# A change to a kernel

A Trainium2 kernel in Tile for eight cores. Each change is traced through the code before it is run; then its result is given, and at the end why.

## The inputs

From the reference program:

~~~python
D_MODEL = 1024
BATCH = 1
SEQ = 512
DEPTH = 1
CHUNK = 64
N_META = 16
LEAD = CHUNK - N_META
Q_BLOCK = 128
FOX_HEADS = 8
FOX_HEAD_DIM = 64
FOX_WIDTH = FOX_HEADS * FOX_HEAD_DIM
GDN_HEADS = 8
GDN_KEY_DIM = 128
GDN_VAL_DIM = 128
GDN_K_WIDTH = GDN_HEADS * GDN_KEY_DIM
GDN_V_WIDTH = GDN_HEADS * GDN_VAL_DIM
GDN_CONV_CH = 2 * GDN_K_WIDTH + GDN_V_WIDTH
CONV_WIDTH = 4
D_FF = ((8 * D_MODEL + 3 * 256 - 1) // (3 * 256)) * 256
IN_SPLIT_SIZES = (FOX_WIDTH, FOX_WIDTH, FOX_WIDTH, FOX_HEADS,
                  GDN_K_WIDTH, GDN_K_WIDTH, GDN_V_WIDTH,
                  GDN_HEADS, GDN_HEADS, GDN_V_WIDTH,
                  D_MODEL, D_MODEL)
IN_WIDTH = sum(IN_SPLIT_SIZES)
ALPHA = (2.0 * DEPTH) ** 0.25
BETA = (8.0 * DEPTH) ** -0.25
LN_EPS = 1e-5
NORM_EPS = 1e-6
kernel_name = 'hybrid_fox_gdn_deepnorm_block'
_drawn_inputs = setup_float32
def setup_float32(seed: int = 0) -> dict:
    key = jax.random.key(0)
    ks = jax.random.split(key, 20)
    def nrm(k, shape, scale):
        return jax.random.normal(k, shape, jnp.float32) * scale
    dt = jnp.exp(jax.random.uniform(ks[8], (DEPTH, GDN_HEADS), jnp.float32,
                                    minval=float(np.log(1e-3)), maxval=float(np.log(1e-1))))
    return {
        'x': nrm(ks[0], (BATCH, SEQ, D_MODEL), 1.0),
        'meta_tokens': nrm(ks[1], (N_META, D_MODEL), 1.0),
        'ln_in_g': 1.0 + nrm(ks[2], (D_MODEL,), 0.02),
        'ln_in_b': nrm(ks[3], (D_MODEL,), 0.02),
        'w_in': nrm(ks[4], (DEPTH, D_MODEL, IN_WIDTH), D_MODEL ** -0.5),
        'b_f': 3.0 + nrm(ks[5], (DEPTH, FOX_HEADS), 0.1),
        'conv_w': nrm(ks[6], (DEPTH, CONV_WIDTH, GDN_CONV_CH), CONV_WIDTH ** -0.5),
        'a_log': jnp.log(jax.random.uniform(ks[7], (DEPTH, GDN_HEADS), jnp.float32, minval=1.0, maxval=16.0)),
        'dt_bias': dt + jnp.log(-jnp.expm1(-dt)),
        'gdn_norm_w': 1.0 + nrm(ks[9], (DEPTH, GDN_VAL_DIM), 0.02),
        'w_out_a': nrm(ks[10], (DEPTH, FOX_WIDTH, D_MODEL), FOX_WIDTH ** -0.5),
        'w_out_b': nrm(ks[11], (DEPTH, GDN_V_WIDTH, D_MODEL), GDN_V_WIDTH ** -0.5),
        'w_o': nrm(ks[12], (DEPTH, D_MODEL, D_MODEL), D_MODEL ** -0.5 * BETA),
        'ln1_g': 1.0 + nrm(ks[13], (DEPTH, D_MODEL), 0.02),
        'ln1_b': nrm(ks[14], (DEPTH, D_MODEL), 0.02),
        'w_gate': nrm(ks[15], (DEPTH, D_MODEL, D_FF), D_MODEL ** -0.5),
        'w_up': nrm(ks[16], (DEPTH, D_MODEL, D_FF), D_MODEL ** -0.5),
        'w_down': nrm(ks[17], (DEPTH, D_FF, D_MODEL), D_FF ** -0.5 * BETA),
        'ln2_g': 1.0 + nrm(ks[18], (DEPTH, D_MODEL), 0.02),
        'ln2_b': nrm(ks[19], (DEPTH, D_MODEL), 0.02),
    }
def setup_float32(seed=0):
    import zlib
    import numpy as np
    out = dict(_drawn_inputs(seed))
    spreads = {}
    factors = {'b_f': 64.0,
     'gdn_norm_w': 24.609,
     'ln1_b': 2.744,
     'ln2_g': 24.606,
     'ln2_b': 24.093,
     'w_out_a': 5.759}
    for name, (base, spread) in spreads.items():
        noise = np.random.default_rng([zlib.crc32(name.encode()), seed]).standard_normal(out[name].shape)
        drawn = base * np.exp(spread * noise) if base else spread * noise
        out[name] = __import__('jax').numpy.asarray(drawn.astype(out[name].dtype))
    for name, factor in factors.items():
        out[name] = (out[name] * factor).astype(out[name].dtype)
    return out
def setup_inputs():
    return {k: jnp.asarray(v).astype(jnp.bfloat16) for k, v in setup_float32(0).items()}
~~~

## The kernel

This version passes the check below.

~~~python
import numpy as np
import ml_dtypes
import concourse.bass as bass
from concourse import mybir
BF = mybir.dt.bfloat16
F32 = mybir.dt.float32
AF = mybir.ActivationFunctionType
OP = mybir.AluOpType
AX = mybir.AxisListType
ALPHA = 2.0 ** 0.25
LN_EPS = 1e-5
NORM_EPS = 1e-6
LN2 = float(np.log(2.0))
D = 1024
DFF = 2816
COL = dict(qa=0, ka=512, va=1024, fa=1536, gb=1544, ab=4616, bb=4624, zb=4632, ga=5656, gbt=6680)
GROUPS = [(0, 3, 112, 384), (3, 5, 384, 640)]
FB = [(0, 128), (128, 128), (256, 96)]
C8 = ("core_a", "core_b", "hbm")
def input_shard_spec():
    return {"w_gate": (None, None, C8), "w_up": (None, None, C8), "w_down": (None, C8, None)}
def _consts():
    p = np.arange(128)
    ident = np.eye(128)
    lstrict = (p[:, None] > p[None, :]).astype(np.float64)
    j = p[:, None]
    i = p[None, :]
    m_d = ((i > j) & (i // 16 == j // 16)).astype(np.float64)
    m_o = ((i > j) & (i // 16 != j // 16)).astype(np.float64)
    neg = np.where(i > j, -1e30, 0.0)
    ones = np.ones((128, 128))
    uext = (p[:, None] <= np.arange(640)[None, :]).astype(np.float64)
    return np.concatenate([ident, lstrict, m_d, m_o, neg, ones, uext], axis=1)
def kernel(tc, ins, outs):
    nc = tc.nc
    out = outs[0]
    G8 = [list(range(8))]
    v, s, pe, gp, sy = nc.vector, nc.scalar, nc.tensor, nc.gpsimd, nc.sync
    w_in = ins["w_in"][0]
    cst_np = _consts()
    cst_d = nc.inline_tensor(cst_np.astype(ml_dtypes.bfloat16), name="cst_d")
    a2 = np.kron(np.ones((2, 2)), np.eye(64)) / 2
    a4 = np.kron(np.ones((4, 4)), np.eye(32)) / 4
    avg_np = np.concatenate([a2, a4], axis=1)
    avg_d = nc.inline_tensor(avg_np.astype(np.float32), name="avg_d")
    import contextlib
    es = contextlib.ExitStack()
    with es:
        cp = es.enter_context(tc.tile_pool(name="cp", bufs=1))
        sp = es.enter_context(tc.tile_pool(name="sp", bufs=1))
        pp = es.enter_context(tc.tile_pool(name="pp", bufs=2, space=bass.MemoryType.PSUM))
        pb = es.enter_context(tc.tile_pool(name="pb", bufs=1, space=bass.MemoryType.PSUM))
        def S(name, shape, dt=BF, bufs=None, tag=None):
            return sp.tile(shape, dt, name=name, tag=tag or name, **({} if bufs is None else dict(bufs=bufs)))
        def PS(shape, dt=F32, q="M"):
            return pp.tile(shape, dt, name="ps" + q, tag=q, bufs=1 if q in "MG" else 2)
        xt = [S(f"x{c}", [128, 1024]) for c in range(5)]
        cst = cp.tile([128, cst_np.shape[1]], BF, name="cst")
        hnT = S("hnT", [128, 8, 640])
        nhalf = cp.tile([128, 8], F32, name="nhalf")
        idpad = cp.tile([128, 512], BF, name="idpad")
        v.memset(idpad[:, 128:512], 0.0)
        v.memset(xt[0][96:112, :], 0.0)
        v.memset(nhalf[:], -0.5)
        epsc = cp.tile([128, 3], F32, name="epsc")
        v.memset(epsc[:], 0.0)
        v.memset(epsc[:, 1:2], LN_EPS / ALPHA ** 2)
        v.memset(hnT[:, :, 0:112], 0.0)
        def loadx(eng, c):
            eng.dma_start(out=xt[c][:], in_=ins["x"][0, 128 * (c - 1):128 * c, :])
        s.dma_start(out=xt[0][112:128, :], in_=ins["meta_tokens"][:, :])
        loadx(sy, 1)
        s.dma_start(out=cst[:, 0:128], in_=cst_d[:, 0:128])
        loadx(sy, 2)
        loadx(s, 3)
        loadx(sy, 4)
        dummy = S("dummy", [128, 1], F32)
        s.activation(out=dummy[:], in_=nhalf[:, 0:1], func=AF.Exp)
        cv = [S(f"cv{jj}", [128, 640]) for jj in range(3)]
        qT = S("qT", [128, 640])
        kT = S("kT", [128, 640])
        P2 = [S(f"P{n}", [128, 640]) for n in range(2)]
        rows = cp.tile([28, 128], BF, name="rows")
        gp.memset(qT[64:128, :], 0.0)
        gp.memset(kT[64:128, :], 0.0)
        for n, nm in enumerate(("ln_in_g", "ln_in_b")):
            gp.dma_start(out=rows[8 * n:8 * n + 8, :], in_=ins[nm][:].rearrange("(k p) -> k p", p=128))
        for t in cv + P2:
            gp.memset(t[:, 0:112], 0.0)
        ident = cst[:, 0:128]
        gp.tensor_copy(out=idpad[:, 0:128], in_=ident)
        lstrict = cst[:, 128:256]
        m_d = cst[:, 256:384]
        m_o = cst[:, 384:512]
        negm = cst[:, 512:640]
        ones = cst[:, 640:768]
        uext = cst[:, 768:1408]
        def warm(n, after=None, w=384):
            pw = pb.tile([128, 1024], F32, name="pw", tag="big")
            with tc.issue_after(after) if after is not None else contextlib.nullcontext():
                for _ in range(n):
                    r = pe.matmul(pw[:, 0:w], idpad[:, 128:256], idpad[:, 128:128 + w], start=True, stop=True)
            return r.ins
        pid_sy = sy.partition_id()
        for jj in range(3):
            sy.dma_start(out=rows[16 + 4 * jj:20 + 4 * jj, :],
                         in_=ins["conv_w"][0, :, 1024 * jj:1024 * jj + 1024][:, bass.ds(pid_sy * 128, 128)])
        wfab = cp.tile([128, 8, 3], BF, name="wfab")
        par = cp.tile([128, 3], BF, name="par")
        wqkv = cp.tile([128, 8, 384], BF, name="wqkv")
        def wslice(col, width, pid):
            return w_in[:, COL[col]:COL[col] + 8 * width][:, bass.ds(pid * width, width)].rearrange("(k p) c -> p k c", p=128)
        def load_qkv(jj):
            sy.dma_start(out=wqkv[:, :, 128 * jj:128 * jj + 128],
                         in_=w_in[:, 1544 + 1024 * jj:2568 + 1024 * jj][:, bass.ds(pid_sy * 128, 128)].rearrange("(k p) c -> p k c", p=128))
        load_qkv(1)
        for n, nm in enumerate(("fa", "ab", "bb")):
            sy.dma_start(out=wfab[:, :, n:n + 1],
                         in_=w_in[:, COL[nm]:COL[nm] + 8][:, bass.ds(pid_sy, 1)].rearrange("(k p) c -> p k c", p=128))
        for n, nm in enumerate(("b_f", "dt_bias", "a_log")):
            sy.dma_start(out=par[:, n:n + 1], in_=ins[nm][:, bass.ds(pid_sy, 1)].partition_broadcast(128).rearrange("p a b -> p (a b)"))
        load_qkv(2)
        load_qkv(0)
        sy.dma_start(out=cst[:, 128:768], in_=cst_d[:, 128:768])
        sy.dma_start(out=cst[:, 768:1408], in_=cst_d[:, 768:1408])
        wvz = cp.tile([128, 8, 192], BF, name="wvz")
        sy.dma_start(out=wvz[:, :, 64:192], in_=wslice("zb", 128, pid_sy))
        sy.dma_start(out=wvz[:, :, 0:64], in_=wslice("va", 64, pid_sy))
        wqk = cp.tile([128, 8, 128], BF, name="wqk")
        sy.dma_start(out=wqk[:, :, 0:64], in_=wslice("qa", 64, pid_sy))
        sy.dma_start(out=wqk[:, :, 64:128], in_=wslice("ka", 64, pid_sy))
        gnw = cp.tile([128, 128], BF, name="gnw")
        sy.dma_start(out=gnw[:], in_=ins["gdn_norm_w"][0:1, :].partition_broadcast(128).rearrange("p a b -> p (a b)"))
        def wchunk(nm, view, shape, tag=None, bufs=1):
            t = cp.tile([128] + list(shape), BF, name="w_" + nm, tag=tag or "w_" + nm, bufs=bufs)
            sy.dma_start(out=t[:], in_=view)
            return t
        def rowsw(ap, r0, n):
            return ap[r0:r0 + n * 128, :].rearrange("(k p) c -> p k c", p=128)
        def gate_chunk(n):
            return wchunk(f"g{n}", w_in[:, COL["ga"] + 512 * n:COL["ga"] + 512 * n + 512].rearrange("(k p) c -> p k c", p=128), (8, 512), tag="wgate", bufs=2)
        wgate = [gate_chunk(0), gate_chunk(1)]
        woa = wchunk("oa", rowsw(ins["w_out_a"][0], 0, 4), (4, 1024))
        wob = cp.tile([128, 8, 1024], BF, name="wob", tag="wob")
        for n in range(2):
            sy.dma_start(out=wob[:, 4 * n:4 * n + 4, :], in_=rowsw(ins["w_out_b"][0], 512 * n, 4))
        wo = [wchunk(f"o{n}", rowsw(ins["w_o"][0], 512 * n, 4), (4, 1024)) for n in range(2)]
        wgu = cp.tile([128, 8, 704], BF, name="wgu")
        sy.dma_start(out=wgu[:, :, 0:352], in_=ins["w_gate"][0].rearrange("(k p) c -> p k c", p=128))
        sy.dma_start(out=wgu[:, :, 352:704], in_=ins["w_up"][0].rearrange("(k p) c -> p k c", p=128))
        wd = cp.tile([128, 3, 1024], BF, name="wd")
        sy.dma_start(out=wd[:, 0:2, :], in_=ins["w_down"][0][0:256, :].rearrange("(k p) c -> p k c", p=128))
        sy.dma_start(out=wd[0:96, 2, :], in_=ins["w_down"][0][256:352, :])
        ln1g = cp.tile([128, 512], BF, name="ln1g")
        for h in range(2):
            sy.dma_start(out=ln1g[64 * h:64 * h + 64, :],
                         in_=ins["ln1_g"][0:1, 512 * h:512 * h + 512].partition_broadcast(64).rearrange("p a b -> p (a b)"))
        b1row = cp.tile([1, 1024], BF, name="b1row")
        sy.dma_start(out=b1row[:], in_=ins["ln1_b"][0:1, :])
        avg = cp.tile([128, 256], F32, name="avg")
        sy.dma_start(out=avg[:], in_=avg_d[:, :])
        ln2g = cp.tile([128, 256], BF, name="ln2g")
        ln2b = cp.tile([128, 256], BF, name="ln2b")
        for t, nm in ((ln2g, "ln2_g"), (ln2b, "ln2_b")):
            for h in range(4):
                sy.dma_start(out=t[32 * h:32 * h + 32, :],
                             in_=ins[nm][0:1, 256 * h:256 * h + 256].partition_broadcast(32).rearrange("p a b -> p (a b)"))
        wgate += [gate_chunk(2), gate_chunk(3)]
        mvs = [S(f"mv{c}", [128, 5], F32) for c in range(5)]
        def stats(c):
            r0 = 96 if c == 0 else 0
            m = mvs[c][r0:128, :]
            x = xt[c][r0:128, :]
            if c in (0, 4):
                junk = S("junk", [128, 1024], tag="sg0")
                s.activation(out=junk[r0:128, :], in_=x, func=AF.Copy, scale=-1.0 / 1024.0, accum_out=m[:, 4:5])
                s.activation(out=junk[r0:128, :], in_=x, func=AF.Square, bias=m[:, 4:5], accum_out=m[:, 1:2])
                return
            st = S(f"st{c}", [128, 2, 6], F32)
            for hh in range(2):
                v.bn_stats(out=st[r0:128, hh, :], in_=x[:, 512 * hh:512 * hh + 512])
            v.bn_aggr(out=m[:, 0:2], in_=st[r0:128].rearrange("p a b -> p (a b)"))
            v.tensor_scalar(out=m[:, 2:3], in0=m[:, 1:2], scalar1=LN_EPS, scalar2=None, op0=OP.add)
            return gp.tensor_tensor(out=m[:, 3:4], in0=m[:, 2:3], in1=nhalf[:, 0:1], op=OP.pow)
        def norm(c):
            r0 = 96 if c == 0 else 0
            m = mvs[c][r0:128, :]
            x = xt[c][r0:128, :]
            if c in (0, 4):
                v.tensor_scalar(out=x, in0=x, scalar1=m[:, 4:5], scalar2=m[:, 3:4], op0=OP.add, op1=OP.mult)
            else:
                v.tensor_scalar(out=x, in0=x, scalar1=m[:, 0:1], scalar2=m[:, 3:4], op0=OP.subtract, op1=OP.mult)
        def to_feature_major(gi, k):
            t0, t1, c0, c1 = GROUPS[gi]
            pst = PS([128, 384], BF, q="BMBG"[k % 4])
            for c in range(t0, t1):
                r0 = 96 if c == 0 else 0
                pe.transpose(pst[:, 128 * (c - t0) + r0:128 * (c - t0) + 128], xt[c][r0:128, 128 * k:128 * k + 128], ident[r0:128, r0:128])
            src = pst[:, c0 - 128 * t0:c1 - 128 * t0]
            if k in ((0, 2, 3, 5, 6), (1, 4, 7))[gi]:
                s.activation(out=hnT[:, k, c0:c1], in_=src, func=AF.Identity, scale=rc[:, k:k + 1], bias=rc[:, 8 + k:9 + k])
            else:
                v.tensor_scalar(out=hnT[:, k, c0:c1], in0=src, scalar1=rc[:, k:k + 1], scalar2=rc[:, 8 + k:9 + k], op0=OP.mult, op1=OP.add)
        ET = mybir.EngineType
        rc = cp.tile([128, 28], F32, name="rc")
        diag = [[cp.tile([128, 128], BF, name=f"dg{jj}{i}") for i in range(4)] for jj in range(3)]
        def dg(jj, i):
            return gp.tensor_scalar(out=diag[jj][i][:], in0=ident, scalar1=rc[:, 16 + 4 * jj + i:17 + 4 * jj + i], scalar2=None, op0=OP.mult)
        def stats_tail(c):
            r0 = 96 if c == 0 else 0
            m = mvs[c][r0:128, :]
            v.tensor_scalar(out=m[:, 2:3], in0=m[:, 1:2], scalar1=1.0 / 1024.0, scalar2=LN_EPS, op0=OP.mult, op1=OP.add)
            gp.tensor_tensor(out=m[:, 3:4], in0=m[:, 2:3], in1=nhalf[r0:128, 0:1], op=OP.pow)
        parf = cp.tile([128, 3], F32, name="parf")
        nea = cp.tile([128, 1], F32, name="nea")
        sc = S("sc", [128, 2, 5], F32)
        sa = S("sa", [128, 2, 5], F32)
        y0 = S("y0", [128, 2, 5], F32)
        ey = S("ey", [128, 2, 5], F32)
        dn = S("dn", [128, 2, 5], F32)
        hi = S("hi", [128, 2, 5])
        lo = S("lo", [128, 2, 5], F32)
        hif = S("hif", [128, 5], F32)
        lob = S("lob", [128, 2, 5])
        bet = S("bet", [128, 5], F32)
        hold = {}
        psf = [None, None]
        def fab(gi):
            t0, t1 = GROUPS[gi][0:2]
            psf[gi] = PS([128, 3, 3], q="AM"[gi])
            for c in range(t0, t1):
                for k in range(8):
                    pe.matmul(psf[gi][:, c - t0, :], hnT[:, k, 128 * c:128 * c + 128], wfab[:, k, :], start=(k == 0), stop=(k == 7))
        def softplus(gi):
            t0, t1 = GROUPS[gi][0:2]
            g = slice(t0, t1)
            p = psf[gi][:, 0:t1 - t0, :]
            sa_, sc_, y_, e_, d_ = [t[:, :, g] for t in (sa, sc, y0, ey, dn)]
            v.tensor_scalar(out=sc[:, 0, g], in0=p[:, :, 0], scalar1=parf[:, 0:1], scalar2=-1.0, op0=OP.add, op1=OP.mult)
            yield
            v.tensor_scalar(out=sc[:, 1, g], in0=p[:, :, 1], scalar1=parf[:, 1:2], scalar2=None, op0=OP.add)
            yield
            v.scalar_tensor_tensor(out=sa_, in0=sc_, scalar=-1.0, in1=sc_, op0=OP.mult, op1=OP.min)
            s.activation(out=sa_, in_=sa_, func=AF.Exp)
            s.activation(out=bet[:, g], in_=p[:, :, 2], func=AF.Tanh, scale=0.5)
            yield
            v.tensor_scalar(out=y_, in0=sa_, scalar1=LN2 - 1.0, scalar2=1.0, op0=OP.mult, op1=OP.add)
            yield
            v.tensor_scalar(out=bet[:, g], in0=bet[:, g], scalar1=0.5, scalar2=0.5, op0=OP.mult, op1=OP.add)
            v.tensor_tensor(out=y_, in0=y_, in1=sa_, op=OP.mult)
            s.activation(out=e_, in_=y_, func=AF.Exp)
            yield
            v.scalar_tensor_tensor(out=d_, in0=sa_, scalar=1.0, in1=e_, op0=OP.add, op1=OP.add)
            yield
            v.scalar_tensor_tensor(out=e_, in0=sa_, scalar=1.0, in1=e_, op0=OP.add, op1=OP.subtract)
            yield
            v.reciprocal(out=d_, in_=d_)
            yield
            v.tensor_tensor(out=e_, in0=e_, in1=d_, op=OP.mult)
            yield
            v.scalar_tensor_tensor(out=sa_, in0=e_, scalar=2.0, in1=y_, op0=OP.mult, op1=OP.add)
            yield
            v.scalar_tensor_tensor(out=sc_, in0=sc_, scalar=0.0, in1=sa_, op0=OP.max, op1=OP.add)
            yield
            v.tensor_scalar(out=sc[:, 1, g], in0=sc[:, 1, g], scalar1=nea[:], scalar2=None, op0=OP.mult)
            yield
            v.tensor_copy(out=hi[:, :, g], in_=sc_)
            yield
            v.tensor_copy(out=hif[:, g], in_=hi[:, 1, g])
            v.tensor_tensor(out=lo[:, :, g], in0=sc_, in1=hi[:, :, g], op=OP.subtract)
            yield
        vz = S("vz", [128, 5, 192])
        vf = vz[:, :, 0:64]
        zw = S("zw", [128, 5, 128])
        decT = S("decT", [128, 5, 128])
        Ebc = S("Ebc", [128, 5, 128])
        egc = S("egc", [128, 5], F32)
        dm = [S(f"dm{n}", [128, 5, 128]) for n in range(3)]
        bigs = [S(f"big{n}", [128, 4096]) for n in range(4)]
        def part(n, i, w):
            return bigs[n][:, 5 * w * i:5 * w * (i + 1)].rearrange("p (c w) -> p c w", w=w)
        Nd, No, Ld, Lo, X0, N2 = [part(0, i, 128) for i in range(6)]
        L2, N4, L4, L8, X1, X2 = [part(1, i, 128) for i in range(6)]
        X3, Qn, QT, Q2, Q2T, Q4 = [part(2, i, 128) for i in range(6)]
        V0, V1, V2 = [part(3, i, 256) for i in range(3)]
        V3, UW = [S(nm, [128, 5, 256]) for nm in ("V3", "UW")]
        kdec = S("kdec", [128, 5, 128])
        MT = S("MT", [128, 5, 128])
        attnT = S("attnT", [128, 5, 128])
        qdT = S("qdT", [128, 5, 128])
        Qe = S("Qe", [128, 5, 128])
        ssk = S("ssk", [128, 5], F32)
        ssq = S("ssq", [128, 5], F32)
        rk = S("rk", [128, 5], F32)
        irk = S("irk", [128, 5], F32)
        bcol = S("bcol", [128, 5], F32)
        brk = S("brk", [128, 5], F32)
        kdc = S("kdc", [128, 5], F32)
        St = S("St", [128, 5, 128])
        Ya = S("Ya", [128, 4, 64])
        Yb = S("Yb", [128, 4, 128])
        def bc3(m, nt):
            return m.unsqueeze(1).broadcast_to([128, nt, 128])
        def evac(o, i, eng, scale=None):
            if eng == "a":
                s.activation(out=o, in_=i, func=AF.Copy, scale=1.0 if scale is None else scale)
            elif scale is None:
                v.tensor_copy(out=o, in_=i)
            else:
                v.tensor_scalar(out=o, in0=i, scalar1=scale, scalar2=None, op0=OP.mult)
        def delta(gi):
            t0, t1, c0, c1 = GROUPS[gi]
            nt = t1 - t0
            n = c1 - c0
            T = range(t0, t1)
            gl = slice(t0, t1)
            sl = slice(128 * t0, c1)
            c1st = max(t0, 1)
            TT = range(c1st, t1)
            q = "AB"[gi]
            ew = v if gi == 0 else gp
            def conv(jj):
                cb = hold["cb"]
                ps = PS([128, 512], q=q)
                for k in range(8):
                    pe.matmul(ps[:, 0:n], wqkv[:, k, 128 * jj:128 * jj + 128], hnT[:, k, c0:c1], start=(k == 0), stop=(k == 7))
                evac(cb[jj][:, c0:c1], ps[:, 0:n], "a")
                ps2 = PS([128, 512], q=q)
                for sh in range(4):
                    pe.matmul(ps2[:, 0:n], diag[jj][3 - sh][:], cb[jj][:, c0 - sh:c1 - sh], start=(sh == 0), stop=(sh == 3))
                th = S("th" + q, [128, 272], F32, bufs=1)
                s.activation(out=th[:, 0:n], in_=ps2[:, 0:n], func=AF.Tanh, scale=0.5)
                v.scalar_tensor_tensor(out=cv[jj][:, c0:c1], in0=th[:, 0:n], scalar=1.0, in1=ps2[:, 0:n], op0=OP.add, op1=OP.mult)
            def norm2(n_, jj):
                sq = hold["sq"]
                if gi == 0 or jj == 1:
                    s.activation(out=sq[n_][:, sl], in_=cv[jj][:, sl], func=AF.Square)
                else:
                    gp.tensor_tensor(out=sq[n_][:, sl], in0=cv[jj][:, sl], in1=cv[jj][:, sl], op=OP.mult)
                pss = PS([128, 8], q=q)
                for c in T:
                    pe.matmul(pss[:, c - t0:c - t0 + 1], sq[n_][:, 128 * c:128 * c + 128], ones[:, 0:1], start=True, stop=True)
                return pss
            def mm_all(dst, lt, r, eng, tiles=T, scale=None):
                ps = PS([128, len(tiles), 128], q=q)
                for m_, c in enumerate(tiles):
                    pe.matmul(ps[:, m_, :], lt[:, c, :], r[:, c, :], start=True, stop=True)
                evac(dst[:, tiles[0]:tiles[-1] + 1, :], ps[:], eng, scale)
            def mm_add(dst, lt, src):
                ps = PS([128, nt, 128], q=q)
                for c in T:
                    pe.matmul(ps[:, c - t0, :], lt[:, c, :], src[:, c, :], start=True, stop=True)
                v.tensor_tensor(out=dst[:, gl, :], in0=ps[:], in1=src[:, gl, :], op=OP.add)
            def mm_vec(dst, src, lt, tiles, eng="a"):
                tiles = list(tiles)
                for a in range(0, len(tiles), 2):
                    two = tiles[a:a + 2]
                    w = slice(two[0], two[-1] + 1)
                    ps = PS([128, len(two), 256], q=q)
                    for m_, c in enumerate(two):
                        if dst is UW:
                            pe.matmul(ps[:, m_, :], ident, src[:, c, :], start=True, stop=False)
                        pe.matmul(ps[:, m_, :], lt[:, c, :], src[:, c, :], start=(dst is not UW), stop=True)
                    if dst is UW:
                        for m_, c in enumerate(two):
                            evac(UW[:, c, :], ps[:, m_, :], eng, brk[:, c:c + 1])
                    elif dst is V1:
                        evac(dst[:, w, :], ps[:], eng)
                    else:
                        v.tensor_tensor(out=dst[:, w, :], in0=ps[:], in1=src[:, w, :], op=OP.add)
            ps = PS([128, 512], q=q)
            for k in range(8):
                pe.matmul(ps[:, 0:n], wqkv[:, k, 128:256], hnT[:, k, c0:c1], start=(k == 0), stop=(k == 7))
                if k < 7:
                    yield
            if gi == 1:
                yield
            if gi == 0:
                yield
            cb = hold["cb"]
            evac(cb[1][:, c0:c1], ps[:, 0:n], "a")
            ps2 = PS([128, 512], q=q)
            for sh in range(4):
                hold["conv"] = pe.matmul(ps2[:, 0:n], diag[1][3 - sh][:], cb[1][:, c0 - sh:c1 - sh], start=(sh == 0), stop=(sh == 3))
            if gi == 0:
                yield
            th = S("th" + q, [128, 272], F32, bufs=1)
            s.activation(out=th[:, 0:n], in_=ps2[:, 0:n], func=AF.Tanh, scale=0.5)
            yield
            hold["stt"] = v.scalar_tensor_tensor(out=cv[1][:, c0:c1], in0=th[:, 0:n], scalar=1.0, in1=ps2[:, 0:n], op0=OP.add, op1=OP.mult)
            yield
            pss = norm2(0, 1)
            yield
            v.tensor_scalar(out=ssk[:, gl], in0=pss[:, 0:nt], scalar1=4 * NORM_EPS, scalar2=None, op0=OP.add)
            yield
            v.reciprocal(out=bcol[:, gl], in_=ssk[:, gl])
            yield
            v.tensor_tensor(out=bcol[:, gl], in0=bcol[:, gl], in1=bet[:, gl], op=OP.mult)
            gp.tensor_tensor(out=rk[:, gl], in0=ssk[:, gl], in1=nhalf[:, gl], op=OP.pow)
            yield
            gm = [[S(f"gm{a}{c}", [128, 128]) for a in range(2)] for c in T]
            psd = PS([128, nt, 128], q=q)
            for c in T:
                g2 = gm[c - t0]
                v.tensor_scalar(out=g2[0][:], in0=uext[:, 0:128], scalar1=hif[:, c:c + 1], scalar2=None, op0=OP.mult)
                v.tensor_scalar(out=g2[1][:], in0=uext[:, 0:128], scalar1=lo[:, 1, c:c + 1], scalar2=None, op0=OP.mult)
                for a in range(2):
                    pe.matmul(psd[:, c - t0, :], lstrict, g2[a][:], start=(a == 0), stop=(a == 1))
                yield
            s.activation(out=decT[:, gl, :], in_=psd[:], func=AF.Exp)
            psk = PS([128, nt, 128], q=q)
            for c in T:
                kc = cv[1][:, 128 * c:128 * c + 128]
                pe.matmul(psk[:, c - t0, :], kc, kc, start=True, stop=True)
            yield
            for c in T:
                v.scalar_tensor_tensor(out=dm[0][:, c, :], in0=psk[:, c - t0, :], scalar=bcol[:, c:c + 1], in1=decT[:, c, :], op0=OP.mult, op1=OP.mult)
            v.tensor_tensor(out=Nd[:, gl, :], in0=dm[0][:, gl, :], in1=bc3(m_d, nt), op=OP.mult)
            gp.tensor_tensor(out=No[:, c1st:t1, :], in0=dm[0][:, c1st:t1, :], in1=bc3(m_o, t1 - c1st), op=OP.mult)
            yield
            psl = PS([128, nt, 256], BF, q=q)
            for c in T:
                pe.transpose(psl[:, c - t0, 0:128], Nd[:, c, :], ident)
            evac(Ld[:, gl, :], psl[:, :, 0:128], "a")
            v.tensor_tensor(out=X0[:, gl, :], in0=bc3(ident, nt), in1=Nd[:, gl, :], op=OP.subtract)
            yield
            mm_all(N2, Ld, Nd, "a")
            mm_all(L2, Nd, Ld, "d")
            yield
            conv(2)
            yield
            mm_all(L4, N2, L2, "a")
            mm_add(X1, L2, X0)
            mm_all(N4, L2, N2, "a")
            yield
            psl = PS([128, nt, 128], BF, q=q)
            for c in TT:
                pe.transpose(psl[:, c - t0, :], No[:, c, :], ident)
            evac(Lo[:, c1st:t1, :], psl[:, c1st - t0:nt, :], "d")
            mm_add(X2, L4, X1)
            mm_all(L8, N4, L4, "a")
            yield
            psg = PS([128, 8], q=q)
            for c in T:
                for a in range(2):
                    pe.matmul(psg[:, c - t0:c - t0 + 1], gm[c - t0][a][:], ones[:, 0:1], start=(a == 0), stop=(a == 1))
            s.activation(out=egc[:, gl], in_=psg[:, 0:nt], func=AF.Exp)
            pst = PS([128, nt, 256], BF, q=q)
            for c in T:
                pe.transpose(pst[:, c - t0, 0:128], cv[2][:, 128 * c:128 * c + 128], ident)
                pe.transpose(pst[:, c - t0, 128:256], cv[1][:, 128 * c:128 * c + 128], ident)
            mm_add(X3, L8, X2)
            for c in T:
                s.activation(out=V0[:, c, 0:128], in_=pst[:, c - t0, 0:128], func=AF.Copy, scale=irk[:, c:c + 1])
                s.activation(out=V0[:, c, 128:256], in_=pst[:, c - t0, 128:256], func=AF.Copy, scale=egc[:, c:c + 1])
                v.tensor_scalar(out=kdec[:, c, :], in0=pst[:, c - t0, 128:256], scalar1=kdc[:, c:c + 1], scalar2=None, op0=OP.mult)
            yield
            mm_all(Qn, Lo, X3, "a", TT, -1.0)
            mm_all(QT, X3, Lo, "d", TT, -1.0)
            mm_vec(V1, V0, X3, T)
            if t0 == 0:
                gp.tensor_scalar(out=UW[:, 0, :], in0=V1[:, 0, :], scalar1=brk[:, 0:1], scalar2=None, op0=OP.mult)
            yield
            mm_all(Q2, QT, Qn, "a", TT)
            mm_vec(V2, V1, Qn, TT)
            mm_all(Q2T, Qn, QT, "a", TT)
            yield
            mm_vec(V3, V2, Q2, TT)
            mm_all(Q4, Q2T, Q2, "a", TT)
            yield
            conv(0)
            yield
            mm_vec(UW, V3, Q4, TT)
            yield
            gp.tensor_tensor(out=dm[2][:, gl, :], in0=decT[:, gl, :], in1=bc3(uext[:, 0:128], nt), op=OP.mult)
            psq = PS([128, nt, 128], q=q)
            for c in TT:
                pe.matmul(psq[:, c - t0, :], cv[1][:, 128 * c:128 * c + 128], cv[0][:, 128 * c:128 * c + 128], start=True, stop=True)
            for c in TT:
                v.scalar_tensor_tensor(out=attnT[:, c, :], in0=psq[:, c - t0, :], scalar=rk[:, c:c + 1], in1=dm[2][:, c, :], op0=OP.mult, op1=OP.mult)
            pse = PS([128, nt, 128], q=q)
            for c in T:
                for a in range(2):
                    pe.matmul(pse[:, c - t0, :], ones, gm[c - t0][a][:], start=(a == 0), stop=(a == 1))
            s.activation(out=Ebc[:, gl, :], in_=pse[:], func=AF.Exp)
            gp.tensor_tensor(out=qdT[:, c1st:t1, :], in0=cv[0][:, 128 * c1st:c1].rearrange("p (c t) -> p c t", t=128), in1=Ebc[:, c1st:t1, :], op=OP.mult)
            pss = norm2(1, 0)
            v.tensor_scalar(out=ssq[:, gl], in0=pss[:, 0:nt], scalar1=128.0 * NORM_EPS, scalar2=512.0 * NORM_EPS * NORM_EPS, op0=OP.mult, op1=OP.add)
        with tc.manual_schedule(engines={ET.DVE, ET.Activation, ET.Pool, ET.PE}):
            warm(20)
            psr = PS([128, 28], BF)
            pe.transpose(psr[:, 0:28], rows[:], ident[0:28, 0:28])
            warm(5)
            stats(0)
            stats(1)
            stats(2)
            stats(4)
            v.tensor_copy(out=rc[:], in_=psr[:, 0:28])
            norm(1)
            stats_tail(0)
            norm(2)
            norm(0)
            dg(1, 0)
            stats(3)
            stats_tail(4)
            for i in range(1, 4):
                last_p = dg(1, i)
            dA, dB = delta(0), delta(1)
            warm(8)
            def adv(g, n=1):
                for _ in range(n):
                    next(g)
            for k in range(8):
                to_feature_major(0, k)
                if k < 2:
                    warm(1, w=256)
                if k == 1:
                    norm(3)
                    norm(4)
                if k > 1:
                    next(dA)
            v.tensor_copy(out=parf[:], in_=par[:])
            cA, cB = softplus(0), softplus(1)
            for k in range(8):
                to_feature_major(1, k)
                if k < 2:
                    next(dA)
                if k == 4:
                    fab(0)
                    s.activation(out=nea[:], in_=parf[:, 2:3], func=AF.Exp)
                    v.tensor_scalar(out=nea[:], in0=nea[:], scalar1=-1.0, scalar2=None, op0=OP.mult)
                if k > 4:
                    adv(cA)
            cb = [S(f"cb{jj}", [128, 640], tag=f"x{jj}") for jj in range(3)]
            hold["cb"] = cb
            hold["sq"] = [S(f"sq{jj}", [128, 640], tag=f"x{3 + jj}") for jj in range(2)]
            for t in cb:
                v.memset(t[:, 96:112], 0.0)
            adv(dA)
            adv(cA, 2)
            fab(1)
            adv(dB, 8)
            adv(cB, 3)
            adv(dA)
            for _ in range(3):
                adv(cA)
                adv(cB)
            adv(dB)
            for _ in range(6):
                adv(cA)
                adv(cB)
            adv(dA, 2)
            adv(dB, 2)
            for _ in range(2):
                adv(cB)
                adv(dA)
            hold["pe"] = hold["conv"].ins
            hold["v"] = hold["stt"].ins
            adv(dA, 5)
            adv(dB, 3)
            adv(dA)
            adv(dB, 3)
            adv(dA)
            adv(dB, 2)
            for gl in (slice(0, 3), slice(3, 5)):
                v.scalar_tensor_tensor(out=irk[:, gl], in0=ssk[:, gl], scalar=0.5, in1=rk[:, gl], op0=OP.mult, op1=OP.mult)
                v.tensor_tensor(out=kdc[:, gl], in0=rk[:, gl], in1=decT[:, gl, 127], op=OP.mult)
                last_v = v.tensor_tensor(out=brk[:, gl], in0=bet[:, gl], in1=rk[:, gl], op=OP.mult)
        with tc.issue_after(last_p.ins):
            for jj in (2, 0):
                for i in range(4):
                    dg(jj, i)
            gp.memset(qT[64:69, :], 1.0)
            gp.memset(qT[96:101, :], 1.0)
        gw = cp.tile([128, 128], F32, name="gw")
        gp.tensor_scalar(out=gw[:], in0=gnw[:], scalar1=0.5, scalar2=None, op0=OP.mult)
        streams = [dA, dB]
        while streams:
            streams = [g for g in streams if next(g, streams) is not streams]
        for c in range(5):
            w = 64 if c == 0 else 192
            ps = PS([128, 192], q="G")
            with tc.issue_after(hold["pe"]):
                for k in range(8):
                    pe.matmul(ps[:, 0:w], hnT[:, k, 128 * c:128 * c + 128], wvz[:, k, 0:w], start=(k == 0), stop=(k == 7))
            s.copy(out=vz[:, c, 0:w], in_=ps[:, 0:w])
            if c > 0:
                thz = S("thz", [128, 128], F32)
                s.activation(out=thz[:], in_=vz[:, c, 64:192], func=AF.Tanh, scale=0.5)
                zz = S("zz", [128, 128], F32)
                with tc.issue_after(last_v.ins):
                    v.scalar_tensor_tensor(out=zz[:], in0=thz[:], scalar=1.0, in1=vz[:, c, 64:192], op0=OP.add, op1=OP.mult)
                gp.tensor_tensor(out=zw[:, c, :], in0=zz[:], in1=gw[:], op=OP.mult)
        Ef = S("Ef", [128, 5], F32)
        v.tensor_copy(out=Ef[:], in_=Ebc[:, :, 127])
        for c in range(1, 5):
            psa = PS([128, 2, 128], q="AABB"[c - 1])
            pe.matmul(psa[:, 0, :], UW[:, c, 128:256], attnT[:, c, :], start=True, stop=True)
            v.tensor_tensor(out=Qe[:, c, :], in0=qdT[:, c, :], in1=psa[:, 0, :], op=OP.subtract)
            if c < 4:
                pe.matmul(psa[:, 1, :], UW[:, c, 128:256], kdec[:, c, :], start=True, stop=True)
                v.scalar_tensor_tensor(out=MT[:, c, :], in0=ident, scalar=Ef[:, c:c + 1], in1=psa[:, 1, :], op0=OP.mult, op1=OP.subtract)
        osc = S("osc", [128, 5], F32)
        oms = S("oms", [128, 5], F32)
        for c in range(0, 5):
            if c > 0:
                pso = PS([128, 128], q="AAABB"[c])
                pe.matmul(pso[:], Qe[:, c, :], St[:, c, :], start=True, stop=False)
                pe.matmul(pso[:], attnT[:, c, :], UW[:, c, 0:128], start=False, stop=True)
                osq = S("osq", [128, 128], BF, bufs=2)
                s.activation(out=osq[:], in_=pso[:], func=AF.Square, accum_out=oms[:, c:c + 1])
                v.scalar_tensor_tensor(out=osc[:, c:c + 1], in0=oms[:, c:c + 1], scalar=1.0 / 128.0, in1=ssq[:, c:c + 1], op0=OP.mult, op1=OP.add)
                gp.tensor_tensor(out=osc[:, c:c + 1], in0=osc[:, c:c + 1], in1=nhalf[:, 0:1], op=OP.pow)
                v.scalar_tensor_tensor(out=Yb[:, c - 1, :], in0=pso[:], scalar=osc[:, c:c + 1], in1=zw[:, c, :], op0=OP.mult, op1=OP.mult)
            if c < 4:
                pss2 = PS([128, 128], q="AAABB"[c])
                if c > 0:
                    pe.matmul(pss2[:], MT[:, c, :], St[:, c, :], start=True, stop=False)
                pe.matmul(pss2[:], kdec[:, c, :], UW[:, c, 0:128], start=(c == 0), stop=True)
                v.tensor_copy(out=St[:, c + 1, :], in_=pss2[:])
        for gi, (t0, t1, c0, c1) in enumerate(GROUPS):
            n = c1 - c0
            ps = PS([128, 512])
            with tc.issue_after(hold["pe"]):
                for k in range(8):
                    pe.matmul(ps[:, 0:n], wqk[:, k, :], hnT[:, k, c0:c1], start=(k == 0), stop=(k == 7))
            s.activation(out=qT[0:64, c0:c1], in_=ps[0:64, 0:n], func=AF.Copy, scale=0.125)
            v.tensor_copy(out=kT[0:64, c0:c1], in_=ps[64:128, 0:n])
        pre = S("pre", [128, 2, 5], F32)
        gp.tensor_copy(out=lob[:], in_=lo[:])
        gp.memset(pre[:, 0, 0:1], 0.0)
        for c in range(1, 5):
            gp.tensor_tensor(out=pre[:, 0, c:c + 1], in0=pre[:, 0, c - 1:c], in1=sc[:, 0, c - 1:c], op=OP.add)
        preb = S("preb", [128, 2, 5])
        gp.tensor_copy(out=preb[:, 0, :], in_=pre[:, 0, :])
        gp.tensor_tensor(out=pre[:, 1, :], in0=pre[:, 0, :], in1=preb[:, 0, :], op=OP.subtract)
        gp.tensor_copy(out=preb[:, 1, :], in_=pre[:, 1, :])
        psc = PS([5, 128])
        for n, (l_, r_) in enumerate(((hi[:, 0, :], uext[:, 0:128]), (lob[:, 0, :], uext[:, 0:128]), (preb[:, 0, :], ones), (preb[:, 1, :], ones))):
            pe.matmul(psc[:], l_, r_, start=(n == 0), stop=(n == 3))
        cu = S("cu", [5, 2, 128])
        v.tensor_copy(out=cu[:, 0, :], in_=psc[:])
        v.tensor_tensor(out=cu[:, 1, :], in0=psc[:], in1=cu[:, 0, :], op=OP.subtract)
        for n, r0 in enumerate((64, 96)):
            gp.tensor_tensor(out=kT[r0:r0 + 5, :].rearrange("p (c t) -> p c t", t=128), in0=cu[:, n, :].unsqueeze(1).broadcast_to([5, 5, 128]),
                            in1=ident[0:5, 0:5].unsqueeze(2).broadcast_to([5, 5, 128]), op=OP.mult)
        for c in range(1, 5):
            ps = pb.tile([128, 1024], F32, name="big", tag="big")
            base = 240
            q = qT[:, 128 * c:128 * c + 128]
            end = 128 * (c + 1)
            e1 = min(end, 384)
            pe.matmul(ps[:, base:base + e1 - 112], q, kT[:, 112:e1], start=True, stop=(c > 2), skip_group_check=True)
            if end > 384:
                pe.matmul(ps[:, 512:512 + end - 384], q, kT[:, 384:end], start=True, stop=False, skip_group_check=True)
            dcol = base + 128 * c - 112
            pe.matmul(ps[:, dcol:dcol + 128], ident, negm, start=False, stop=True, skip_group_check=True)
            nkeys = end - 112
            nmx = S(f"nmx{c}", [128, 1], F32)
            v.reduce_max(out=nmx[:], in_=ps[:, base:base + nkeys], axis=AX.X, negate=True)
            P = P2[c % 2]
            sm = S(f"sm{c}", [128, 2], F32)
            s.activation(out=P[:, 112:end], in_=ps[:, base:base + nkeys], func=AF.Exp, bias=nmx[:], accum_out=sm[:, 0:1])
            v.reciprocal(out=sm[:, 1:2], in_=sm[:, 0:1])
            pt = PS([128, 5, 128], BF)
            for kc in range(c + 1):
                pe.transpose(pt[:, kc, :], P[:, 128 * kc:128 * kc + 128], ident)
            PT = S("PT", [128, 5, 128], BF, bufs=2)
            evac(PT[:, 0:c + 1, :], pt[:, 0:c + 1, :], "a")
            py = PS([128, 64])
            for kc in range(c + 1):
                pe.matmul(py[:], PT[:, kc, :], vf[:, kc, :], start=(kc == 0), stop=(kc == c))
            v.tensor_scalar(out=Ya[:, c - 1, :], in0=py[:], scalar1=sm[:, 1:2], scalar2=None, op0=OP.mult)
        pid_v = v.partition_id()
        hoT = S("hoT", [128, 8, 64])
        with tc.issue_after(hold["v"]):
            v.tensor_copy(out=hoT[:].rearrange("p k (t q) -> p k t q", q=16),
                      in_=hnT[:, :, 128:640].rearrange("p k (t q) -> p k t q", q=128)[:, :, :, bass.ds(pid_v * 16, 16)])
        sg = [S(f"sg{n}", [128, 8, 64], F32) for n in range(2)]
        def gate(n):
            ps = PS([128, 4, 64], q="G")
            for m in range(4):
                for k in range(8):
                    pe.matmul(ps[:, m, :], wgate[n][:, k, 128 * m:128 * m + 128], hoT[:, k, :], start=(k == 0), stop=(k == 7))
            dst = sg[n // 2][:, 4 * (n % 2):4 * (n % 2) + 4, :]
            s.activation(out=dst, in_=ps[:], func=AF.Tanh, scale=0.5)
            gp.tensor_scalar(out=dst, in0=dst, scalar1=1.0, scalar2=0.5 / ALPHA, op0=OP.add, op1=OP.mult)
        for n in range(4):
            gate(n)
        R1a = S("R1a", [64, 8, 64])
        R1b = S("R1b", [64, 8, 128])
        pat = "R (S p) t f -> S (t p) R f"
        with tc.collective(replica_groups=G8, shared_outs=[R1a[:], R1b[:]], sems=2) as cc:
            ia = cc.remote_dma_broadcast_einops(R1a[:], Ya[:], remote_sem=cc.sems[0], rearrange=pat)
            ib = cc.remote_dma_broadcast_einops(R1b[:], Yb[:], remote_sem=cc.sems[1], rearrange=pat)
            cc.wait_inc(cc.sems[0], ia, acquire=[R1a[:]])
            cc.wait_inc(cc.sems[1], ib, acquire=[R1b[:]])
        yT = S("yT", [128, 12, 64], tag="x2")
        pst = PS([128, 4, 64], BF, q="A")
        for n in range(4):
            pe.transpose(pst[:, n, :], R1a[:, 2 * n:2 * n + 2, :].rearrange("p a b -> p (a b)"), ident[0:64, 0:64])
        v.tensor_copy(out=yT[:, 0:4, :], in_=pst[:])
        pst = PS([128, 8, 64], BF, q="B")
        for n in range(8):
            pe.transpose(pst[:, n, :], R1b[:, n, :], ident[0:64, 0:64])
        s.copy(out=yT[:, 4:8, :], in_=pst[:, 0:4, :])
        v.tensor_copy(out=yT[:, 8:12, :], in_=pst[:, 4:8, :])
        mixT = S("mixT", [128, 8, 64], tag="x1")
        tA = S("tA", [128, 8, 64], F32, tag="x0")
        psA = PS([128, 8, 64], q="A")
        for m in range(8):
            for k in range(4):
                pe.matmul(psA[:, m, :], woa[:, k, 128 * m:128 * m + 128], yT[:, k, :], start=(k == 0), stop=(k == 3))
        v.tensor_tensor(out=tA[:], in0=sg[0][:], in1=psA[:], op=OP.mult)
        for hh in range(4):
            psB = PS([128, 2, 64], q="BM"[hh % 2])
            for m in range(2):
                for k in range(8):
                    pe.matmul(psB[:, m, :], wob[:, k, 128 * (2 * hh + m):128 * (2 * hh + m) + 128], yT[:, 4 + k, :], start=(k == 0), stop=(k == 7))
            sl = slice(2 * hh, 2 * hh + 2)
            tB = S("tB", [128, 2, 64], F32, bufs=2)
            v.tensor_tensor(out=tB[:], in0=sg[1][:, sl, :], in1=psB[:], op=OP.mult)
            v.tensor_tensor(out=mixT[:, sl, :], in0=tB[:], in1=tA[:, sl, :], op=OP.add)
        def ln_parts(ps, tagn, a, xm, mid):
            st = S("lst" + tagn, [128, 9], F32)
            v.bn_stats(out=st[:, 0:6], in_=ps[:])
            v.bn_aggr(out=st[:, 6:8], in_=st[:, 0:6])
            v.scalar_tensor_tensor(out=st[:, 7:8], in0=st[:, 6:7], scalar=st[:, 6:7], in1=st[:, 7:8], op0=OP.mult, op1=OP.add)
            v.tensor_scalar(out=st[:, 8:9], in0=st[:, 6:7], scalar1=-1.0, scalar2=None, op0=OP.mult)
            pq = PS([128, 3], q="G")
            pair = pe.matmul(pq[:], avg[:, a:a + 128], st[:, 6:9], start=True, stop=True).ins
            mm = S("lmm" + tagn, [128, 5], F32)
            v.tensor_tensor(out=mm[:, 0:3], in0=pq[:], in1=epsc[:], op=OP.add)
            v.scalar_tensor_tensor(out=mm[:, 3:4], in0=mm[:, 0:1], scalar=mm[:, 2:3], in1=mm[:, 1:2], op0=OP.mult, op1=OP.add)
            gp.tensor_tensor(out=mm[:, 4:5], in0=mm[:, 3:4], in1=nhalf[:, 0:1], op=OP.pow)
            mid(xm, mm[:, 2:3])
            return mm[:, 4:5], pair
        psz = PS([128, 512], q="A")
        for jj in range(4):
            for hh in range(2):
                o = psz[64 * hh:64 * hh + 64, 0:512] if jj == 0 else psz[64 * hh:64 * hh + 64, 128 * jj:128 * jj + 128]
                pe.matmul(o, hoT[:, 4 * hh + jj, :], idpad[:] if jj == 0 else ident, start=(jj == 0), stop=False,
                          tile_position=(0, 64 * hh), skip_group_check=True)
        for k in range(8):
            for hh in range(2):
                last_o = pe.matmul(psz[64 * hh:64 * hh + 64, :], mixT[:, k, :], wo[k // 4][:, k % 4, 512 * hh:512 * hh + 512], start=False, stop=(k == 7),
                          tile_position=(0, 64 * hh), skip_group_check=True)
        xn = S("xn", [128, 512], tag="x3")
        xm = S("xm", [128, 512], tag="x4")
        hP = [S(f"hP{n}", [128, 4, 64]) for n in range(2)]
        pT = [PS([128, 256], q="BM"[n]) for n in range(2)]
        for n in range(2):
            pe.matmul(pT[n][:], idpad[0:1, 128:256], idpad[0:1, 128:384], start=True, stop=False, skip_group_check=True)
            for jj in range(4):
                k = 4 * n + jj
                pe.matmul(pT[n][:, 64 * jj:64 * jj + 64], b1row[0:1, 128 * k:128 * k + 128], ones[0:1, 0:64], start=False, stop=False, skip_group_check=True)
        warm(4, last_o.ins)
        def centre(o, nm):
            v.scalar_tensor_tensor(out=o[:], in0=psz[:], scalar=nm, in1=ln1g[:], op0=OP.add, op1=OP.mult)
        rstd, pair = ln_parts(psz, "1", 0, xm, centre)
        warm(7, pair)
        v.tensor_scalar(out=xn[:], in0=xm[:], scalar1=rstd, scalar2=None, op0=OP.mult)
        for n in range(2):
            for jj in range(4):
                last_t = pe.matmul(pT[n][:, 64 * jj:64 * jj + 64], xn[64 * n:64 * n + 64, 128 * jj:128 * jj + 128], ident[64 * n:64 * n + 64, 64 * n:64 * n + 64],
                          start=False, stop=(jj == 3), skip_group_check=True)
        v.tensor_copy(out=hP[0][:].rearrange("p k t -> p (k t)"), in_=pT[0][:])
        s.copy(out=hP[1][:].rearrange("p k t -> p (k t)"), in_=pT[1][:])
        warm(12, last_t.ins)
        def h1blk(k):
            return hP[k // 4][:, k % 4, :]
        hall = S("hall", [128, 2, 8, 256], tag="big0")
        part_ = S("partial", [128, 4, 1024], tag="big1")
        R2 = S("R2", [128, 2, 8, 256], tag="big2")
        ev = cp.tile([128, 8, 1024], BF, name="ev", tag="wob")
        actT = S("actT", [128, 3, 2, 256], tag="hnT")
        with tc.collective(replica_groups=G8, shared_outs=[hall[:], R2[:], ev[:]], sems=6) as cc:
            for n in range(2):
                inc = cc.remote_dma_broadcast_einops(hall[:, n], hP[n][:].rearrange("p k t -> p (k t)"), remote_sem=cc.sems[n], repeat="R p f -> S p R f")
                cc.wait_inc(cc.sems[n], inc, acquire=[hall[:, n]])
            for hf in range(2):
                psu = [[PS([128, 256], q=("AA", "BB", "MG")[m][g]) for g in range(2)] for m in range(3)]
                for n in range(2):
                    for m, (o, w) in enumerate(FB):
                        for g in range(2):
                            for kk, k in enumerate(range(4 * n, 4 * n + 4)):
                                mv_ = hall[:, n].rearrange("p r (k t i) -> p t r k i", k=4, t=4)[:, 2 * hf:2 * hf + 2, :, kk, :]
                                pe.matmul(psu[m][g][0:w, :], wgu[:, k, 352 * g + o:352 * g + o + w], mv_, start=(n == 0 and kk == 0), stop=(n == 1 and kk == 3))
                for m, (o, w) in enumerate(FB):
                    tf = S("tf", [128, 256], F32, bufs=2)
                    s.activation(out=tf[0:w, :], in_=psu[m][0][0:w, :], func=AF.Tanh, scale=0.5)
                    sf = S("sf", [128, 256], F32, bufs=2)
                    v.scalar_tensor_tensor(out=sf[0:w, :], in0=tf[0:w, :], scalar=1.0, in1=psu[m][0][0:w, :], op0=OP.add, op1=OP.mult)
                    v.scalar_tensor_tensor(out=actT[0:w, m, hf, :], in0=sf[0:w, :], scalar=0.5 / ALPHA, in1=psu[m][1][0:w, :], op0=OP.mult, op1=OP.mult)
            def down(hf, nh):
                for t2 in range(2):
                    psd = PS([128, 512], q="AB"[t2])
                    for m, (o, w) in enumerate(FB):
                        pe.matmul(psd[:], actT[0:w, m, hf, 128 * t2:128 * t2 + 128], wd[0:w, m, 512 * nh:512 * nh + 512], start=(m == 0), stop=(m == 2))
                    o_ = part_[:, 2 * hf + t2, 512 * nh:512 * nh + 512]
                    if t2 == 0:
                        s.copy(out=o_, in_=psd[:])
                    else:
                        v.tensor_copy(out=o_, in_=psd[:])
                return sum(cc.remote_dma_broadcast_einops(
                    R2[32 * fq:32 * fq + 32, hf], part_[:, 2 * hf:2 * hf + 2, 256 * fq:256 * fq + 256],
                    remote_sem=cc.sems[2 + hf], rearrange="R (S p) t f -> S (t p) R f") for fq in (2 * nh, 2 * nh + 1))
            def finish(hf):
                psy = PS([128, 256], q="AB"[hf])
                for j in range(2):
                    for fq in range(4):
                        o_ = psy[32 * fq:32 * fq + 32, 128 * j:256] if j == 0 else psy[32 * fq:32 * fq + 32, 128:256]
                        pe.matmul(o_, h1blk(2 * fq + j)[:, 32 * hf:32 * hf + 32], idpad[:, 0:256] if j == 0 else ident, start=(j == 0), stop=False,
                                  tile_position=(0, 32 * fq), skip_group_check=True)
                for r in range(8):
                    pe.matmul(psy[:], ident, R2[:, hf, r, :], start=False, stop=(r == 7), skip_group_check=True)
                xf = S(f"xf{hf}", [128, 256], F32, tag=f"sg{hf}")
                def centre_g(o, nm, psy=psy):
                    v.scalar_tensor_tensor(out=o[:], in0=psy[:], scalar=nm, in1=ln2g[:], op0=OP.add, op1=OP.mult)
                rstd, _ = ln_parts(psy, f"2{hf}", 128, xf, centre_g)
                fin = S(f"fin{hf}", [128, 256])
                v.scalar_tensor_tensor(out=fin[:], in0=xf[:], scalar=rstd, in1=ln2b[:], op0=OP.mult, op1=OP.add)
                return fin
            def gather(hf, fin):
                tot = sum(cc.remote_dma_broadcast_einops(
                    ev[32 * hf:32 * hf + 32, :, 256 * fq:256 * fq + 256], fin[32 * fq:32 * fq + 32, :],
                    remote_sem=cc.sems[4 + hf], repeat="R p f -> S p R f") for fq in range(4))
                cc.wait_inc(cc.sems[4 + hf], tot, acquire=[ev[32 * hf:32 * hf + 32]])
                for t2 in range(2):
                    eng = (sy, s)[t2]
                    q0 = 32 * hf + 16 * t2
                    r0 = 256 * hf + 128 * t2
                    eng.dma_start(out=out[0, r0:r0 + 128, :].rearrange("(r i) f -> i r f", r=8), in_=ev[q0:q0 + 16, :, :])
            tot = down(0, 0) + down(0, 1)
            cc.wait_inc(cc.sems[2], tot, acquire=[R2[:, 0]])
            tot = down(1, 0) + down(1, 1)
            cc.wait_inc(cc.sems[3], tot, acquire=[R2[:, 1]])
            fin0 = finish(0)
            fin1 = finish(1)
            gather(0, fin0)
            gather(1, fin1)
~~~

## The check

Each version is built for the chip and then run in the instruction-level simulator with its race detector on. The run must end, and the outputs must be finite and agree with the reference within bounds. A version can fail by a data race, a semaphore race, a deadlock, NaN or inf, wrong values, a read of memory that it has not written, or a refusal by the build. The simulator fills memory that was never written with NaN and refuses most reads of bytes that still belong to an earlier tile. Tile gives a tile its slot at its first write; tiles of one tag take their slots in the order in which the code first writes them, while other ready work may be reordered; a deadlock over slots is found when the kernel is built.

## Change 1, to the kernel above

~~~diff
--- before.py
+++ after.py
@@ -506,14 +506,12 @@
             for i in range(1, 4):
                 last_p = dg(1, i)
             dA, dB = delta(0), delta(1)
-            warm(8)
+            warm(5)
             def adv(g, n=1):
                 for _ in range(n):
                     next(g)
             for k in range(8):
                 to_feature_major(0, k)
-                if k < 2:
-                    warm(1, w=256)
                 if k == 1:
                     norm(3)
                     norm(4)
@@ -538,28 +536,28 @@
                 v.memset(t[:, 96:112], 0.0)
             adv(dA)
             adv(cA, 2)
+            adv(dA, 2)
             fab(1)
             adv(dB, 8)
-            adv(cB, 3)
+            adv(dA)
+            for _ in range(3):
+                adv(cB)
+                adv(cA)
             adv(dA)
             for _ in range(3):
                 adv(cA)
                 adv(cB)
             adv(dB)
-            for _ in range(6):
+            for _ in range(3):
                 adv(cA)
                 adv(cB)
-            adv(dA, 2)
-            adv(dB, 2)
-            for _ in range(2):
-                adv(cB)
-                adv(dA)
             hold["pe"] = hold["conv"].ins
             hold["v"] = hold["stt"].ins
-            adv(dA, 5)
-            adv(dB, 3)
+            adv(dA, 6)
+            adv(cB, 5)
+            adv(dB, 2)
             adv(dA)
-            adv(dB, 3)
+            adv(dB, 6)
             adv(dA)
             adv(dB, 2)
             for gl in (slice(0, 3), slice(3, 5)):
~~~

### Trace

1. The diff, hunk by hunk, without judgement.
 - Hunk 1: `warm(8)` becomes `warm(5)`. This touches tile `pw`, tag `big` (two banks), and the PE queue only.
 - Hunk 1: the two `warm(1, w=256)` calls for k = 0 and 1 go. The same tag is touched.
 - Hunk 2: `adv(dA, 2)` is placed before `fab(1)`. One `adv(dA)` and three `cB`/`cA` pairs replace `adv(cB, 3)`.
 - Hunk 2: `for _ in range(6)` becomes `range(3)`, and `adv(dA, 2)`, `adv(dB, 2)` and the two-trip `cB`/`dA` loop go.
 - Hunk 2: after the `hold` lines the sequence is now `adv(dA, 6)`, `adv(cB, 5)`, `adv(dB, 2)`, `adv(dA)`, `adv(dB, 6)`, `adv(dA)`, `adv(dB, 2)`. Tags A, B, M, x0 to x4 and the small softplus tiles are reached through the generators.

2. Warm matmuls. `r = pe.matmul(pw[:, 0:w], idpad[:, 128:256], ...)` writes zeros into a tile nobody reads, and the return value of the shortened call is not used. The calls with an anchor (`warm(4, last_o.ins)` and later) are untouched. `idpad` is memset and copied at the top. Does a later `big` tile rely on warm having written it? The attention `ps` reads `base:base + nkeys`. For c=1 that is columns 240 to 383, and its own start matmul covers them. For c=4, 240 to 511 and 512 to 767 are both covered by start matmuls. Closed; only PE clock warmth changes.

3. Count of softplus yields. In order: 1 `sc[:, 0, g]`, 2 `sc[:, 1, g]`, 3 `sa_`/Exp/Tanh into `bet`, 4 `y_`, 5 `bet` affine with `y_` and Exp, 6 `d_`, 7 `e_`, 8 reciprocal, 9 `e_*d_`, 10 `sa_`, 11 `sc_`, 12 `nea`, 13 `hi`, 14 `hif` and `lo`. A fifteenth `next` would raise StopIteration.
 - New cA: k = 5, 6, 7 give 3; `adv(cA, 2)` gives 5; the `cB`/`cA` loop gives 8; the next loop 11; the last loop 14.
 - New cB: 3, 6, 9, then `adv(cB, 5)` gives 14.
 Both land on 14 exactly, so no exception is raised and no piece is dropped.

4. Count of delta yields.
 - dA: 1 to 7 are k=0..6 and 8 is k=7. Then 9 is evac and conv, 10 tanh, 11 stt, 12 norm2, 13 `ssk`, 14 reciprocal, 15 `bcol*bet` and `rk`, 16 to 18 `gm` for c = 0, 1, 2, 19 `decT` and `psk`, 20 `dm`/`Nd`/`No`, 21 `psl`/`Ld`/`X0`.
 - dB lacks the extra yield after conv: 9 is evac, conv and tanh, 10 stt, 11 norm2, 12 `ssk`, 13 reciprocal, 14 `bcol*bet`, 15 and 16 `gm` for c = 3, 4, 17 `decT`, 18 `dm`, 19 `psl`.
 - Old totals: dA 8, 9, 10, 12, 14, 19, 20, 21; dB 8, 9, 11, 14, 17, 19.
 - New totals: dA 8, 9, 11, 12, 13, 19, 20, 21; dB 8, 9, 11, 17, 19.
 The end points agree, 21 and 19.

5. Does any generator read a softplus tile before it is written? Tile draws dependences from tracing order, so a read traced first would find memory not yet written.
 - `bet` for dA is read at trip 15, inside `adv(dA, 6)` (14 to 19). cA is at 14 by then, and piece 5 wrote the final `bet`.
 - `hif` and `lo[:, 1, c]` for c = 0..2 are read at dA 16 to 18. cA piece 14 ran in the last pair loop, one line group earlier.
 - `bet` for columns 3:5 is read at dB 14, inside `adv(dB, 6)` (12 to 17); `adv(cB, 5)` has finished cB.
 - `hif`/`lo` for c = 3, 4 are read at dB 15 and 16, also after cB 14.
 - `nea` is written at k == 4, before cA piece 12 and cB piece 12.
 All close.

6. Other cross-group reads. dB 9 convolves `cb[1][:, c0 - sh:c1 - sh]` from column 381; columns 381 to 383 come from dA 9's `evac(cb[1][:, c0:c1]...)`, traced earlier. For dA, columns 109 to 111 come from `v.memset(t[:, 96:112], 0.0)`, placed before `adv(dA)`. `sq[0]` (tag x3) is now first written at dA 12, after both loops of `to_feature_major` have traced their reads of `xt[3]`. The closing loop reads `decT[:, gl, 127]`, `rk` and `ssk`; dA is at 21 and dB at 19, past 19 and 17. Closed.

7. PSUM slots under `tc.manual_schedule`, which pins engine order. Could a tag wait on a release that sits behind it?
 - Tag A, two slots: `ps` (dA 1), `psf[0]`, `ps2` (dA 9), `pss` (12), `psd` (16), `psk` (19), `psl` (21). `psf[0]` is last read at cA 3, before dA 9; `ps2` at dA 11, before `pss`; `pss` at 13, `psd` at 19, `psk` at 20. Each release precedes the allocation that needs it.
 - Tag M, one slot: `psf[1]` comes after the k=5 transpose tile, whose evacuation is traced earlier. `psf[1]` is last read at cB 3, traced before the `hold` lines. The next M tile is the q/k projection, issued after `hold["pe"]`, so it waits on reads already ahead of it.
 - Tag B: dB 1, 9, 11, 15, 17, 19 in turn, with reads at 9, 10, 12, 17, 18. Closed.

8. A cycle between engines? For dA 9 to 12 the chain is PE conv, ACT tanh, DVE stt, ACT square, PE `pss`. In the new order `fab(1)` and eight dB matmuls lie between conv and `pss` on PE, and depend on `hnT` and loaded weights, on nothing in that chain. DVE runs cA 4 and 5 before the stt; the Exp and Tanh ACT feeds were traced earlier. On Pool, `No` (dA 20) now precedes `rk` of dB 14; `No` needs `dm[0]`, which needs `psk` and `bcol` of group 0, none depending on dB 14. Every dependence points backward in tracing order, so the pinned queues cannot form a loop.

9. The anchors. `hold["conv"]` is set last by dB 9 in both versions. `hold["stt"]` was set last by dB 10; now dB stands at 9 there, so it holds dA 11's stt. `with tc.issue_after(hold["v"])` thus lets the `hoT` copy move earlier on DVE. Can it then read unfinished `hnT`? Its reads of columns 128:640 are traced after all `to_feature_major` writes and get data dependences; those writers precede dA 11 in their queues. `hoT` is its own tag. `gate` takes tag G behind the five `wvz` tiles, which follow `hold["pe"]`, so an early `hoT` cannot pull gate ahead of them. The anchor is ordering only; closed.

10. Weighing. Counts, first writes, slot releases and pinned queues all close. The riskiest new access is dA's reading of `hif`/`lo` at trips 16 to 18 inside `adv(dA, 6)`, closed by cA reaching 14 in the `range(3)` loop just before it. The second risk is the earlier `hoT` anchor, closed by traced data dependences. Values are computed by the same instructions on the same operands. The forecast is a pass.

Verdict before the run: it passes the check (chance of passing: 95 in 100).

### Result

The version passed the check.

## Why change 1 passed

A near version read memory that it had not written, or went out of bounds:

~~~text
concourse.bass_interp.WorkerFailure: Worker process crashed during simulation: 1 (exit code 1), 2 (exit code 1), 3 (exit code 1), 4 (exit code 1), 5 (exit code 1), 6 (exit code 1), 7 (exit code 1), 8 (exit code 1)
Worker 1 raised RuntimeError: Attempt to read data for sbuf tensor lo_241 (id: 72) accessed memory that's partially uninitialized
(The other workers' errors are in this exception's `raised`, and on stderr.)
~~~

From that version to this one:

~~~diff
--- before.py
+++ after.py
@@ -554,6 +554,6 @@
             hold["pe"] = hold["conv"].ins
             hold["v"] = hold["stt"].ins
-            adv(dA, 5)
-            adv(cB, 2)
+            adv(dA, 6)
+            adv(cB, 5)
             adv(dB, 2)
             adv(dA)
~~~

The easiest place to break is the B stream's decay step. `delta(1)` reads `hif[:, c:c + 1]` and `lo[:, 1, c:c + 1]` for c = 3, 4 at its trips 15 and 16, and only the fourteenth piece of `softplus(1)` writes those columns. Three `adv(cB)` loops bring cB to 9, and `adv(cB, 5)` brings it to exactly 14. dB stands at 9 there and reaches trips 15 and 16 inside `adv(dB, 6)`, so the writers are traced first.

The near version has `adv(cB, 2)`: cB stops at 11 and nothing resumes it, because `streams` holds only dA and dB. Its last three pieces, the `nea` product, `hi`, and `hif` with `lo`, are never traced for columns 3 and 4. The message reports `lo_241` as "partially uninitialized", which fits. The failing reader is likely the whole-tile `gp.tensor_copy(out=lob[:], in_=lo[:])`; the message does not name it.

The other changed line, `adv(dA, 5)`, leaves dA one trip shorter, at 20, and `streams` resumes it, so it cannot leave `lo` unwritten. The rule, that a read of memory the kernel has not written can fail, comes from the check and the message.

The trace in hindsight. The forecast was right. Step 3 decided it by counting cB as 3, 6, 9, then 14, together with step 5, which set `adv(cB, 5)` before dB trips 15 and 16. Step 10 ranked dA's reads at trips 16 to 18 first, while the near version's fault lies on the cB side, which step 5 had closed. The result settles the doubts over slot release in step 7, queue order in step 8 and the earlier `hoT` anchor in step 9, in the build and the simulator only; a chip run of this order is not run. No step rested on a left-out line.

To carry over. When hand-interleaved generators are re-spaced, total the advances of each one to its last piece, and check that the piece writing each column is traced before any consumer's trip, especially for a generator that no later drain loop finishes.
